# A change to a kernel

A Trainium2 kernel in Tile. Each change is traced through the code before it is run; then its result is given, and at the end why.

## The inputs

From the reference program:

~~~python
D_MODEL = 1024
BATCH = 1
SEQ = 1024
DEPTH = 1
GRID_W = 64
CTX_LEN = 256
NORM_EPS = 1e-6
RW_HEADS = 4
RW_HD = 64
RW_W = RW_HEADS * RW_HD
RW_DECAY_RANK = 64
RW_ICLR_RANK = 64
RW_GATE_RANK = 128
RW_GN_EPS = 64e-5
RW_SPLITS = [RW_W, 2 * RW_W, 3 * RW_W, 3 * RW_W + RW_DECAY_RANK, 3 * RW_W + RW_DECAY_RANK + RW_ICLR_RANK]
RW_COLS = 3 * RW_W + RW_DECAY_RANK + RW_ICLR_RANK + RW_GATE_RANK
SSM_HEADS = 8
SSM_HD = 64
SSM_W = SSM_HEADS * SSM_HD
SSM_GROUPS = 2
SSM_STATE = 64
SSM_CHUNK = 128
SSM_CONV = 3
SSM_CONV_CH = SSM_W + 2 * SSM_GROUPS * SSM_STATE
SSM_COLS = SSM_W + SSM_CONV_CH + SSM_HEADS
GLA_HEADS = 4
GLA_DK = 32
GLA_DV = 64
GLA_KW = GLA_HEADS * GLA_DK
GLA_VW = GLA_HEADS * GLA_DV
GLA_GATE_RANK = 16
GLA_TAU = 16.0
GLA_CHUNK = 64
GLA_COLS = 2 * GLA_KW + GLA_VW + GLA_GATE_RANK + GLA_VW
IN_COLS = RW_COLS + SSM_COLS + GLA_COLS
MIX_W = RW_W + SSM_W + GLA_VW
N_GROUPS = 4
EXPERTS_PER_GROUP = 4
N_EXPERTS = N_GROUPS * EXPERTS_PER_GROUP
TOP_K = 2
~~~

The reference program's inputs, by name, type and shape:

~~~text
x: float32 [1, 1024, 1024]
c: float32 [1, 1024]
ctx: float32 [1, 256, 1024]
c_ctx: float32 [1024]
ada_w: float32 [1, 1024, 6144]
ada_b: float32 [1, 6144]
norm1_g: float32 [1, 1024]
norm2_g: float32 [1, 1024]
w_in: float32 [1, 1024, 3096]
w_out: float32 [1, 1024, 1024]
rw_mu_prev: float32 [1, 1024]
rw_mu_next: float32 [1, 1024]
rw_w0: float32 [1, 2, 256]
rw_w2: float32 [1, 2, 64, 256]
rw_a0: float32 [1, 2, 256]
rw_a2: float32 [1, 2, 64, 256]
rw_g2: float32 [1, 128, 256]
rw_k_k: float32 [1, 256]
rw_k_a: float32 [1, 256]
rw_r_k: float32 [1, 256]
rw_gn_g: float32 [1, 256]
rw_gn_b: float32 [1, 256]
ssm_conv_w: float32 [1, 3, 3, 768]
ssm_conv_b: float32 [1, 768]
ssm_dt_bias: float32 [1, 2, 8]
ssm_a_log: float32 [1, 2, 8]
ssm_d: float32 [1, 8]
ssm_norm_g: float32 [1, 512]
gla_ga2: float32 [1, 2, 16, 128]
gla_gb: float32 [1, 2, 128]
gla_norm_g: float32 [1, 256]
moe_rg_w: float32 [1, 1024, 4]
moe_rg_b: float32 [1, 4]
moe_re_w: float32 [1, 1024, 16]
moe_re_b: float32 [1, 16]
moe_w1: float32 [1, 16, 1024, 512]
moe_w3: float32 [1, 16, 1024, 512]
moe_w2: float32 [1, 16, 512, 1024]
final_g: float32 [1024]
~~~

## The kernel

This version passes the check below. Parts that the changes do not touch are left out, as marked.

~~~python
import math
from contextlib import ExitStack
import concourse.bass as bass
import concourse.tile as tile
from concourse import mybir
from concourse._compat import with_exitstack
import concourse._compat as _compat
def _quiet(msg, *args, **kwargs):
    pass
_compat.warn_once_per_call_stack = _quiet
_compat.log.warn_once_per_call_stack = _quiet
F = mybir.dt.float32
FR = mybir.dt.float32r
I32 = mybir.dt.int32
U32 = mybir.dt.uint32
AF = mybir.ActivationFunctionType
OP = mybir.AluOpType
AX = mybir.AxisListType
PSUM = bass.MemoryType.PSUM
DRAM = bass.MemoryType.DRAM
D = 1024
NK = 8
TC = 256
TL = 1024
TT = TC + TL
EPS = 1e-6
KAPPA = math.exp(-0.5)
def dap(src, off, ap):
    return bass.AP(tensor=src.tensor, offset=src.offset + off, ap=ap)
def ranges(lat_only):
    r = [] if lat_only else [(0, 256)]
    return r + [(256, 768), (768, 1280)]
class Net:
    pass
def sigma(eng, out, t):
    eng.tensor_scalar(out, t, 0.5, 0.5, op0=OP.mult, op1=OP.add)
def consts(g):
    nc, P = g.nc, g.pers
    g.ident = P.tile([128, 128], F, name="ident")
    jp = P.tile([128, 128], F, name="jp")
    nc.gpsimd.iota(jp, pattern=[[1, 128]], base=0, channel_multiplier=-1, allow_small_or_imprecise_dtypes=True)
    nc.vector.tensor_scalar(g.ident, jp, 0.0, None, op0=OP.is_equal)
    g.jp = jp
    g.onesm = P.tile([128, 128], F, name="onesm")
    nc.vector.memset(g.onesm, 1.0)
    g.blk64 = P.tile([128, 128], F, name="blk64")
# ... lines 47 to 49 left out
    g.epsc = P.tile([128, 4], F, name="epsc")
# ... lines 51 to 54 left out
def params(g):
    nc, P, a = g.nc, g.pers, g.a
    rows = g.st.tile([128, 128], F, name="prow")
    rows2 = g.st.tile([128, 128], F, name="prow2")
    nc.vector.memset(rows, 0.0)
    nc.vector.memset(rows2, 0.0)
    g.col = {}
    at = [0, 0]
    def add(k, name, src, n):
        t = (rows, rows2)[k]
        g.col[name] = (k, at[k])
        nc.gpsimd.dma_start(t[at[k]:at[k] + n, :], dap(src, 0, [[128, n], [1, 128]]))
        at[k] += n
    add(0, "n1", a["norm1_g"], 8)
    add(0, "n2", a["norm2_g"], 8)
    add(0, "adab", a["ada_b"], 48)
    add(0, "mup", a["rw_mu_prev"], 8)
    add(0, "mun", a["rw_mu_next"], 8)
    add(0, "w0", a["rw_w0"], 4)
    add(0, "a0", a["rw_a0"], 4)
    add(0, "kk", a["rw_k_k"], 2)
    add(0, "ka", a["rw_k_a"], 2)
    add(0, "rk", a["rw_r_k"], 2)
    add(0, "gng", a["rw_gn_g"], 2)
    add(0, "gnb", a["rw_gn_b"], 2)
    add(0, "gb", a["gla_gb"], 2)
    add(0, "glan", a["gla_norm_g"], 2)
    add(0, "ssmn", a["ssm_norm_g"], 4)
    add(1, "cw", a["ssm_conv_w"], 54)
    add(1, "cb", a["ssm_conv_b"], 6)
    g.pc = P.tile([128, 2, 128], F, name="pc")
    ps = g.ps.tile([128, 512], F, tag="tp", name="pst")
    nc.tensor.transpose(ps[:, 0:128], rows, g.ident)
    nc.tensor.transpose(ps[:, 128:256], rows2, g.ident)
    nc.vector.tensor_copy(g.pc.rearrange("p a b -> p (a b)"), ps[:, 0:256])
    def col(name, j=0, n=1):
        k, o = g.col[name]
        return g.pc[:, k, o + j:o + j + n]
    g.c = col
    g.hb = P.tile([128, 8], F, name="hb")
    k, o = g.col["w0"]
    nc.vector.tensor_scalar(g.hb, g.pc[:, 0, o:o + 8], 0.5, None, op0=OP.mult)
    nc.vector.tensor_scalar(g.pc[:, 1, 0:60], g.pc[:, 1, 0:60], 0.5, None, op0=OP.mult)
    g.mu0 = P.tile([128, 8], F, name="mu0")
    nc.vector.scalar_tensor_tensor(g.mu0, col("mup", 0, 8), -1.0, col("mun", 0, 8), op0=OP.mult, op1=OP.subtract)
    nc.vector.tensor_scalar_add(g.mu0, g.mu0, 1.0)
def conditions(g):
    nc, P, a = g.nc, g.pers, g.a
    rows = g.st.tile([16, 128], F, name="crow")
    for j, n in enumerate(("c", "c_ctx")):
        nc.sync.dma_start(rows[8 * j:8 * j + 8, :], dap(a[n], 0, [[128, 8], [1, 128]]))
    ps = g.ps.tile([128, 512], F, tag="tp", name="pcd")
    nc.tensor.transpose(ps[:, 0:16], rows, g.ident[0:16, 0:16])
    cr = ps[:, 0:16].rearrange("p (j k) -> p k j", j=2)
    g.sg = sg = P.tile([128, 8, 2], F, name="csig")
    nc.scalar.activation(sg, cr, AF.Tanh, scale=0.5)
    sigma(nc.vector, sg, sg)
    nc.vector.tensor_mul(sg, sg, cr)
    g.cond = P.tile([128, 8, 2, 2], FR, name="cond")
    hi, lo = g.cond[:, :, 0, :], g.cond[:, :, 1, :]
    nc.vector.tensor_copy(hi, sg)
    nc.vector.tensor_sub(lo, sg, hi.bitcast(F))
    g.mods = P.tile([128, 48, 2], F, name="mods")
def ada_first(g, gr):
    nc = g.nc
    ps = g.ps.tile([128, 512], F, tag="gm", name="psa1")
    for k in range(8):
        if k % 4 == 0:
            w = g.st.tile([128, 4, 512], F, tag="aw", name="aw", bufs=3)
            nc.sync.dma_start(w, dap(g.a["ada_w"], 128 * 6144 * k + 512 * gr, [[6144, 128], [128 * 6144, 4], [1, 512]]))
        nc.tensor.matmul(ps[0:2, :], g.sg[:, k, :], w[:, k % 4, :], start=k == 0, stop=k == 7)
    row = g.st.tile([2, 512], F, name="arow", tag="arow", bufs=2)
    nc.vector.tensor_copy(row, ps[0:2, :])
    return row
def ada_first_mods(g, gr, row):
    nc = g.nc
    pt = g.ps.tile([128, 4, 2], F, tag="tp", name="psat1")
    for j in range(4):
        nc.tensor.transpose(pt[:, j], row[:, 128 * j:128 * j + 128], g.ident[0:2, 0:2])
    nc.vector.tensor_add(g.mods[:, 4 * gr:4 * gr + 4, :], pt,
                         g.c("adab", 4 * gr, 4)[:, :, None].to_broadcast([128, 4, 2]))
def ada(g, grs):
    nc = g.nc
    for gr in grs:
        ps = g.ps.tile([128, 512], F, tag="mm", name="psa")
        for j in range(4):
            c0 = 512 * gr + 128 * j
            hi, lo = load_split(g, [(c0, c0 + 128)], src=g.a["ada_w"], ncol=6144)
            o = ps[0:4, 128 * j:128 * j + 128]
            for k in range(8):
                cond = g.cond[:, k].rearrange("p q c -> p (q c)")
                nc.tensor.matmul(o, cond, hi[:, k, :], start=k == 0, stop=False)
                nc.tensor.matmul(o, cond, lo[:, k, :], start=False, stop=k == 7)
        pt = g.ps.tile([128, 4, 2, 2], F, tag="mm", name="psat")
        for j in range(4):
            row = g.wst.tile([4, 128], F, name="modrow", tag="modrow", bufs=2)
            nc.vector.tensor_copy(row, ps[0:4, 128 * j:128 * j + 128])
            nc.tensor.transpose(pt[:, j].rearrange("p q c -> p (q c)"), row, g.ident[0:4, 0:4])
        m = g.mods[:, 4 * gr:4 * gr + 4, :]
        nc.vector.tensor_add(m, pt[:, :, 0, :], g.c("adab", 4 * gr, 4)[:, :, None].to_broadcast([128, 4, 2]))
        nc.vector.tensor_add(m, m, pt[:, :, 1, :])
def rows_x(g, tls):
    nc = g.nc
    for tl in tls:
        src, r0 = (g.a["ctx"], tl * 128) if tl < 2 else (g.a["x"], (tl - 2) * 128)
        x = g.st.tile([128, D], F, tag="xt", name="xt", bufs=3)
        nc.sync.dma_start(x, dap(src, r0 * D, [[D, 128], [1, D]]))
        rs = g.st.tile([128, 1], F, tag="rs", name="rs", bufs=4)
        sq = g.st.tile([128, D], F, tag="rsq", name="rsq", bufs=1)
        nc.scalar.activation(sq, x, AF.Square, accum_out=rs)
        nc.scalar.activation(rs, rs, AF.Sqrt, scale=1.0 / D, bias=g.epsc[:, 0:1])
        nc.vector.reciprocal(rs, rs)
        nc.vector.tensor_scalar(x, x, rs, None, op0=OP.mult)
        for hf in range(2):
            pt = g.ps.tile([128, 4, 128], F, tag="mm", name="pth")
            for j in range(4):
                nc.tensor.transpose(pt[:, j, :], x[:, (4 * hf + j) * 128:(4 * hf + j + 1) * 128], g.ident)
            dst = g.xT[:, 4 * hf:4 * hf + 4, tl * 128:(tl + 1) * 128]
            if hf:
                nc.scalar.activation(dst, pt, AF.Copy)
            else:
                nc.vector.tensor_copy(dst, pt)
def norm1(g, ks):
    nc, P = g.nc, g.pers
    n, k0 = len(ks), ks[0]
    gs = P.tile([128, n, 2], F, name=f"gs1{k0}")
    nc.vector.scalar_tensor_tensor(gs, g.mods[:, 8 + k0:8 + k0 + n, :], 1.0,
                                   g.c("n1", k0, n)[:, :, None].to_broadcast([128, n, 2]), op0=OP.add, op1=OP.mult)
    for k in ks:
        for t, st in ((slice(0, TC), 1), (slice(TC, TT), 0)):
            x, hi = g.xT[:, k, t], g.hhi[:, k, t]
            s, b = gs[:, k - k0, st:st + 1], g.mods[:, k, st:st + 1]
            nc.scalar.activation(hi, x, AF.Identity, scale=s, bias=b)
            nc.vector.tensor_scalar(x, x, s, b, op0=OP.mult, op1=OP.add)
            (nc.gpsimd if k % 3 == 2 else nc.vector).tensor_sub(g.hlo[:, k, t], x, hi.bitcast(F))
def load_split(g, cols, src=None, ncol=3096, into=None):
    nc = g.nc
    src = g.a["w_in"] if src is None else src
    n = sum(b - a for a, b in cols)
    raw = g.wst.tile([128, 8, 128], F, tag="wraw", name="wraw", bufs=2)[:, :, 0:n]
    if into is None:
        hi = g.wst.tile([128, 8, 128], FR, tag="whi", name="whi", bufs=2)[:, :, 0:n]
        lo = g.wst.tile([128, 8, 128], FR, tag="wlo", name="wlo", bufs=2)[:, :, 0:n]
    else:
        hi, lo = into
    o = 0
    for a, b in cols:
        nc.sync.dma_start(raw[:, :, o:o + b - a], dap(src, a, [[ncol, 128], [128 * ncol, 8], [1, b - a]]))
        o += b - a
    nc.scalar.activation(hi, raw, AF.Copy)
    g.nsplit = getattr(g, "nsplit", 0) + 1
    (nc.gpsimd if g.nsplit % 2 else nc.vector).tensor_sub(lo, raw, hi.bitcast(F))
    return hi, lo
def mm3(nc, ps, whi, wlo, xhi, xlo):
    for k in range(8):
        nc.tensor.matmul(ps, whi(k), xhi(k), start=k == 0, stop=False)
        nc.tensor.matmul(ps, whi(k), xlo(k), start=False, stop=False)
        nc.tensor.matmul(ps, wlo(k), xhi(k), start=False, stop=k == 7)
def proj_ct(g, cols, lat_only, evac):
    hi, lo = load_split(g, cols)
    n = sum(b - a for a, b in cols)
    for t0, t1 in ranges(lat_only):
        ps = g.ps.tile([128, 512], F, tag="mm", name="psi")
        mm3(g.nc, ps[0:n, 0:t1 - t0], lambda k: hi[:, k, :], lambda k: lo[:, k, :],
            lambda k: g.hhi[:, k, t0:t1], lambda k: g.hlo[:, k, t0:t1])
        evac(ps, t0, t1)
def rw_proj(g, j):
    nc = g.nc
    lat_only = j in (0, 1, 7)
    u = g.tmp.tile([128, 1284], F, tag="u", name="u", bufs=1)
    for z in (0, 257, 1282):
        nc.gpsimd.memset(u[:, z:z + 1], 0.0)
    def evac(ps, t0, t1):
        o = 1 if t0 == 0 else 2
        nc.scalar.activation(u[:, t0 + o:t1 + o], ps[:, 0:t1 - t0], AF.Copy)
    proj_ct(g, [(128 * j, 128 * j + 128)], lat_only, evac)
    if j in (0, 1):
        g.rv = g.tmp.tile([128, 2, TT], F, tag="rv", name="rv", bufs=1)
    if j == 2:
        g.k2 = g.tmp.tile([128, 2, TT], F, tag="k2", name="k2", bufs=1)
    if j < 6:
        out = g.k2[:, j % 2] if j in (2, 3) else g.rv[:, j // 4]
    else:
        out = g.tmp.tile([128, TT], F, tag="wa", name="wa", bufs=1)
# ... lines 239 to 249 left out
SEGS = [(0, 256, (0, 0))] + [(256 + 256 * i, 256, (4 + 4 * i, 16 - 4 * i)) for i in range(4)]
HS = [slice(0, 64), slice(64, 128)]
def chunks(t):
    return t.rearrange("p (c t) -> p c t", t=64)
def flip(v, d):
    return v[:, ::-1, ::-1] if d else v
def rw_consts(g):
    nc, P = g.nc, g.pers
    g.wa2 = P.tile([128, 2, 256], F, name="wa2")
    nc.sync.dma_start(g.wa2[0:64], dap(g.a["rw_w2"], 0, [[256, 64], [64 * 256, 2], [1, 256]]))
    nc.sync.dma_start(g.wa2[64:128], dap(g.a["rw_a2"], 0, [[256, 64], [64 * 256, 2], [1, 256]]))
    g.g2 = P.tile([128, 256], F, name="g2")
    nc.sync.dma_start(g.g2, dap(g.a["rw_g2"], 0, [[256, 128], [1, 256]]))
    g.m01 = P.tile([128, 256], F, name="m01")
    nc.gpsimd.memset(g.m01, 1.0)
    nc.gpsimd.memset(chunks(g.m01)[:, :, 0:1], 0.0)
    g.mG = P.tile([128, 128], F, name="mG")
    for p0, c0, thr, op in ((0, 0, 0.0, OP.is_gt), (64, 0, -64.0, OP.is_gt), (0, 64, 64.0, OP.is_ge),
                            (64, 64, 0.0, OP.is_ge)):
        nc.vector.tensor_scalar(g.mG[p0:p0 + 64, c0:c0 + 64], g.jp[p0:p0 + 64, c0:c0 + 64], thr, None, op0=op)
    g.PC = P.tile([128, 4, 20], F, name="PC")
    g.PCx = P.tile([128, 20, 4, 2], F, name="PCx")
    nc.gpsimd.memset(g.PCx, 0.0)
    g.xD = g.dram.tile([128, 20, 512], F, name="xD")
    g.bktD = g.dram.tile([128, 20, 512], F, name="bktD")
    g.mrD = g.dram.tile([128, 20, 512], F, name="mrD")
    g.rD = g.dram.tile([128, 20, 256], F, name="rD")
    g.mabD = g.dram.tile([2, 128, 20, 128], F, name="mabD")
    g.sD = g.dram.tile([2, 128, 20, 128], F, name="sD")
    g.vtD = g.dram.tile([20, 64, 512], F, name="vtD")
    g.bvD = g.dram.tile([2, 128, TL], F, name="bvD")
    g.gtD = g.dram.tile([2, 128, TL], F, name="gtD")
    z = P.tile([32, 32], F, name="z32")
    nc.gpsimd.memset(z, 0.0)
    for b in range(2):
        for h in range(2):
            nc.sync.dma_start(g.sD[b, 64 * h + 32:64 * h + 64].rearrange("s p (d t) -> s (p d) t", d=2)[:, :, 0:32],
                              z[:, None, :].to_broadcast([32, 40, 32]))
def rw_norm(g, b, k):
    nc = g.nc
    kk = g.tmp.tile([128, TT], F, tag="kk", name="kk", bufs=1)
    nc.vector.tensor_scalar(kk, k, g.c("kk", b), None, op0=OP.mult)
    sqs = []
    for (t0, t1), tag in zip(ranges(False), ("AR", "AR", "BK")):
        n = t1 - t0
        sq = g.tmp.tile([128, 512], F, tag=tag, name="sqn", bufs=2)[:, 0:n]
        nc.scalar.activation(sq, kk[:, t0:t1], AF.Square)
        ps = g.ps.tile([128, 512], F, tag="tp", name="pskk")
# ... lines 298 to 302 left out
def rw_seg(g, b, s, r, k, v, wa, kk):
    nc = g.nc
    t0, n, pos = SEGS[s]
    T = lambda tag, bufs=2, w=256: g.tmp.tile([128, w], F, tag=tag, name=tag, bufs=bufs)
# ... lines 307 to 309 left out
    for d in range(2):
# ... lines 311 to 317 left out
        pt = g.ps.tile([128, 4, 128], F, tag="tp", name="ptv")
# ... lines 319 to 323 left out
        ps = g.ps.tile([128, 2, 256], F, tag="tp", name="psl")
# ... lines 325 to 360 left out
        G = T("G", 2, 1024).rearrange("p (c h t) -> p c h t", h=2, t=128)[:, 0:nch]
        for h in range(2):
            for c0 in range(0, nch, 4):
                pg = g.ps.tile([128, 4, 128], F, tag="gm", name="psg")
# ... lines 365 to 377 left out
        for c0 in range(0, nch, 4):
            pt = g.ps.tile([128, 4, 128], F, tag="gm", name="ptb")
# ... lines 380 to 383 left out
def rw_bonus(g, b, r, k, v):
    nc = g.nc
    for t0 in (0, 256, 512, 768):
        tt = slice(TC + t0, TC + t0 + 256)
        rk = g.tmp.tile([128, 256], F, tag="cum", name="rk", bufs=2)
        nc.vector.scalar_tensor_tensor(rk, r[:, tt], g.c("rk", b), k[:, tt], op0=OP.mult, op1=OP.mult)
        pb = g.ps.tile([128, 512], F, tag="tp", name="pbo")
        nc.tensor.matmul(pb[:, 0:256], g.blk64, rk, start=True, stop=True)
        bv = g.tmp.tile([128, 256], F, tag="cex", name="bv", bufs=2)
        nc.vector.tensor_mul(bv, pb[:, 0:256], v[:, tt])
        nc.sync.dma_start(g.bvD[b, :, t0:t0 + 256], bv)
def rw_gate(g, gl):
    nc = g.nc
    for b in range(2):
        for t0 in (0, 256, 512, 768):
            pg = g.ps.tile([128, 512], F, tag="tp", name="pgt")
            nc.tensor.matmul(pg[:, 0:256], g.g2[:, 128 * b:128 * b + 128], gl[:, TC + t0:TC + t0 + 256], start=True, stop=True)
            gt = g.tmp.tile([128, 256], F, tag="cum", name="gt", bufs=2)
            nc.scalar.activation(gt, pg[:, 0:256], AF.Copy)
            nc.sync.dma_start(g.gtD[b, :, t0:t0 + 256], gt)
def rw_inverse(g, bs, p0, p1):
    nc, W = g.nc, g.tmp
    U = 2 * (p1 - p0)
    NU = U * len(bs)
    n = 4 * NU
    m = n // 2
    Dm = W.tile([128, 32, 32], F, tag="Dm", name="Dm", bufs=1)
# ... lines 411 to 414 left out
    at = lambda w, h, i: (w * 2 + h) * NU + i * U
# ... lines 416 to 420 left out
    tmp = W.tile([128, 256], F, tag="sq", name="Dt", bufs=2)
# ... lines 422 to 427 left out
    DT = W.tile([128, 32, 32], F, tag="t2", name="DT", bufs=1)
    nc.vector.tensor_copy(DT[0:m], Dm[0:m].rearrange("p s t -> p t s"))
    dtD = g.dram.tile([m, 32, 32], F, tag="dtD", name="dtD", bufs=2)
    s2D = g.dram.tile([m, 32, 32], F, tag="s2D", name="s2D", bufs=2)
# ... lines 432 to 438 left out
    t1 = W.tile([128, 32, 32], F, tag="t1", name="t1", bufs=1)[:, 0:NU]
    t2 = W.tile([128, 32, 32], F, tag="t2", name="t2", bufs=1)[:, 0:NU]
# ... lines 441 to 446 left out
    for i0 in range(0, NU, 16):
        px = g.ps.tile([128, 16, 32], F, tag="gm", name="px")
        p2 = g.ps.tile([128, 16, 32], F, tag="gm", name="px2")
# ... lines 450 to 460 left out
def rw_step(g, p):
    nc = g.nc
    T = g.rw
    cd = T.tile([128, 2048], F, tag="cd", name="cd", bufs=2)
    X = cd[:, 0:512].rearrange("p (q h t) -> p q h t", q=4, h=2)
    BKT = cd[:, 512:1024].rearrange("p (q t) -> p q t", q=4)
    S = cd[:, 1024:1280].rearrange("p (b d t) -> p b d t", b=2, d=2)
    nc.sync.dma_start(cd[:, 0:512], g.xD[:, p])
    nc.sync.dma_start(S.rearrange("p b d t -> p b (d t)"), g.sD[:, :, p].rearrange("b s t -> s b t"))
    uv = T.tile([128, 4, 2, 64], F, tag="uv", name="uv", bufs=3)
    Z = T.tile([128, 4, 2, 64], F, tag="Z", name="Z", bufs=3)
    for h in range(2):
        o = HS[1 - h]
        src = g.vtD[p].rearrange("t (q h c) -> t q h c", q=4, h=2)[:, :, h, :]
# ... lines 475 to 480 left out
    if p < 19:
        nc.sync.dma_start(cd[:, 512:1024], g.bktD[:, p])
        g.Zd = T.tile([128, 4, 2, 64], F, tag="Zd", name="Zd", bufs=1)
        nc.gpsimd.tensor_mul(g.Zd, Z, g.PCx[:, p, :, :, None].to_broadcast([128, 4, 2, 64]))
    pa = g.ps.tile([128, 4, 64], F, tag="ch", name="pa")
# ... lines 486 to 488 left out
    rh = T.tile([128, 4, 64], F, tag="rh", name="rh", bufs=2)
    nc.vector.tensor_copy(rh, pa)
    pb = g.ps.tile([128, 4, 64], F, tag="ch", name="pb")
# ... lines 492 to 496 left out
    if p < 19:
        g.pz = g.ps.tile([128, 4, 64], F, tag="ch", name="pz")
# ... lines 499 to 503 left out
    MR = cd[:, 1280:1792].rearrange("p (q h t) -> p q h t", q=4, h=2)
    R = cd[:, 1792:2048].rearrange("p (q t) -> p q t", q=4)
    nc.sync.dma_start(cd[:, 1280:1792], g.mrD[:, p])
    nc.sync.dma_start(cd[:, 1792:2048], g.rD[:, p])
    py = g.ps.tile([128, 2, 2, 64], F, tag="rg", name="py")
# ... lines 509 to 515 left out
    if p == 4:
        g.y = T.tile([128, 2, TL], F, tag="y", name="y")
# ... lines 518 to 523 left out
def rw_finish(g):
    nc = g.nc
    T = lambda: g.rw.tile([128, 2048], F, tag="cd", name="fw", bufs=2).rearrange("p (i t) -> p i t", i=2)
    for b in range(2):
# ... lines 528 to 531 left out
        for t0 in (0, 512):
            ts = slice(t0, t0 + 512)
            pm = g.ps.tile([128, 512], F, tag="ch", name="pm")
# ... lines 535 to 538 left out
        for t0 in (0, 512):
            pv = g.ps.tile([128, 512], F, tag="ch", name="pv")
# ... lines 541 to 552 left out
def plain_proj(g, name, c0, lat_only, silu):
    nc = g.nc
    d = g.sp[name] = g.dram.tile([128, TT], F, tag="sp_" + name, name="sp_" + name)
    def evac(ps, t0, t1):
        n = t1 - t0
        o = g.tmp.tile([128, 512], F, tag="o2", name="po", bufs=2)[:, 0:n]
        nc.scalar.activation(o, ps[:, 0:n], AF.Copy, scale=0.5 if silu else 1.0)
        if silu:
            half_silu(g, o, n)
        nc.sync.dma_start(d[:, t0:t1], o)
    proj_ct(g, [(c0, c0 + 128)], lat_only, evac)
def half_silu(g, o, n):
    t = g.tmp.tile([128, 512], F, tag="o3", name="th", bufs=2)[:, 0:n]
    g.nc.scalar.activation(t, o, AF.Tanh)
    g.nc.vector.scalar_tensor_tensor(o, t, 1.0, o, op0=OP.add, op1=OP.mult)
def z_proj(g, j):
    plain_proj(g, f"z{j}", 1024 + 128 * j if j < 4 else 2840 + 128 * (j - 4), True, True)
def qk_proj(g, j):
    plain_proj(g, "qk"[j], 2312 + 128 * j, j == 0, False)
def conv_proj(g, j):
    nc = g.nc
    lat_only = j == 5
    gr = g.tmp.tile([128, 1284], F, tag="u", name="gr", bufs=1)[:, 0:1188].rearrange("p (r c) -> p r c", c=66)
    gc = g.tmp.tile([128, 258], F, tag="gc", name="gc", bufs=1)
    for e in (gr[:, 0, :], gr[:, 17, :], gr[:, :, 0], gr[:, :, 65], gc[:, 0:1], gc[:, 257:258]):
        nc.gpsimd.memset(e, 0.0)
    def evac(ps, t0, t1):
        if t0 == 0:
            nc.scalar.activation(gc[:, 1:257], ps[:, 0:256], AF.Copy)
        else:
            r = 1 + (t0 - TC) // 64
            nc.scalar.activation(gr[:, r:r + 8, 1:65], ps.rearrange("p (r c) -> p r c", c=64), AF.Copy)
    proj_ct(g, [(1536 + 128 * j, 1664 + 128 * j)], lat_only, evac)
    d = g.sp[f"x{j}"] = g.dram.tile([128, TT], F, tag=f"sp_x{j}", name=f"sp_x{j}")
    w = lambda tap: g.c("cw", 6 * tap + j)
    def conv(t0, t1, src, taps):
        out = g.tmp.tile([128, 512], F, tag="o2", name="co", bufs=2)[:, 0:t1 - t0]
        o = out.rearrange("p (r c) -> p r c", c=64) if t0 else out
        nc.scalar.activation(o, src(1, 1), AF.Identity, scale=w(4), bias=g.c("cb", j))
        for dy, dx in taps:
            nc.vector.scalar_tensor_tensor(o, src(dy, dx), w(3 * dy + dx), o, op0=OP.mult, op1=OP.add)
        half_silu(g, out, t1 - t0)
        nc.sync.dma_start(d[:, t0:t1], out)
# ... lines 596 to 600 left out
def tc_proj(g):
    nc = g.nc
    g.vgD = g.dram.tile([10, 128, 280], F, name="vgD")
    hi = g.tmp.tile([128, 8, 280], FR, tag="rv", name="thi", bufs=1)
    lo = g.tmp.tile([128, 8, 280], FR, tag="k2", name="tlo", bufs=1)
    o = 0
    for a, b in ((2568, 2696), (2696, 2824), (2824, 2840), (2304, 2312)):
        load_split(g, [(a, b)], into=(hi[:, :, o:o + b - a], lo[:, :, o:o + b - a]))
        o += b - a
    for tl in range(10):
        ts = slice(128 * tl, 128 * tl + 128)
        ps = g.ps.tile([128, 512], F, tag="mm", name="pst")
        mm3(nc, ps[:, 0:280], lambda k: g.hhi[:, k, ts], lambda k: g.hlo[:, k, ts], lambda k: hi[:, k, :],
            lambda k: lo[:, k, :])
        v = g.tmp.tile([128, 280], F, tag="o2", name="vgo", bufs=2)
        nc.vector.tensor_copy(v, ps[:, 0:280])
        nc.sync.dma_start(g.vgD[tl], v)
def gla_consts(g):
    nc, P = g.nc, g.pers
    g.ga2 = P.tile([16, 2, 128], F, name="ga2")
    nc.sync.dma_start(g.ga2, dap(g.a["gla_ga2"], 0, [[128, 16], [16 * 128, 2], [1, 128]]))
    g.mA = P.tile([128, 2, 64], I32, name="mA")
    f = g.st.tile([128, 2, 64], F, name="mAf")
    for i in range(2):
        o = slice(64 * i, 64 * i + 64)
        nc.vector.tensor_scalar(f[o, 0], g.jp[o, 64 * i:64 * i + 64], 0.0, None, op0=OP.is_ge)
        nc.vector.tensor_scalar(f[o, 1], g.jp[o, 64 * i:64 * i + 64], 0.0, None, op0=OP.is_le)
    nc.vector.tensor_copy(g.mA, f)
def gla_states(g):
    nc = g.nc
    W = g.gl
    glT = W.tile([16, TT], F, name="glT")
    for tl in range(10):
        pt = g.ps.tile([128, 512], F, tag="gl", name="ptg")
        nc.tensor.transpose(pt[0:16, 0:128], g.vg[:, tl, 256:272], g.ident)
        nc.scalar.activation(glT[:, 128 * tl:128 * tl + 128], pt[0:16, 0:128], AF.Copy)
    T = lambda tag, bufs=1: W.tile([128, 512], F, tag=tag, name=tag, bufs=bufs)
    g.gq = [W.tile([128, 3, TL], F, name=f"gq{d}") for d in range(2)]
    g.gS = W.tile([128, 2, 20, 64], F, name="gS")
    sc = 32 ** -0.5
    la = W.tile([128, 2, TT], F, tag="la", name="la")
    for d in range(2):
        for t0, t1 in ranges(False):
            ps = g.ps.tile([128, 512], F, tag="gl", name="pgz")
# ... lines 645 to 652 left out
    for d in range(2):
# ... lines 654 to 657 left out
        for t0, t1 in ranges(False)[:1] + ranges(True)[::1 - 2 * d]:
# ... lines 659 to 667 left out
            tot = W.tile([128, 8], F, tag="tot", name="tot", bufs=2)
# ... lines 669 to 684 left out
            for tl in tls:
                pt = g.ps.tile([128, 512], F, tag="gl", name="ptk")
                nc.tensor.transpose(pt[:, 0:128], ke[:, 128 * tl - t0:128 * tl - t0 + 128], g.ident)
                kt = W.tile([128, 128], F, tag="ke", name="ke", bufs=2)
                nc.scalar.activation(kt, pt[:, 0:128], AF.Copy)
                for i in (0, 1)[::1 - 2 * d]:
# ... lines 691 to 694 left out
                    pk = g.ps.tile([128, 64], F, tag="gl", name="pkv")
# ... lines 696 to 700 left out
def gla_out(g):
    nc = g.nc
    W = g.gl
    for gr in range(2):
        att = W.tile([128, 2 * TT], F, tag="la", name="att", bufs=1)
        asum = att[:, 0:1024].rearrange("p (h j t) -> p h j t", h=4, j=4)
        for h in range(4):
            hs = slice(32 * h, 32 * h + 32)
            ps = g.ps.tile([128, 2, 4, 64], F, tag="gl", name="pat")
# ... lines 710 to 721 left out
        for hp in range(2):
            oT = W.tile([128, 512], F, tag="oT", name="oT", bufs=2)
            for i in range(2):
                po = g.ps.tile([128, 4, 64], F, tag="gl", name="po")
# ... lines 726 to 739 left out
        for hp in range(2):
            sq = W.tile([128, 512], F, tag=("mn", "cum")[hp], name="gsq", bufs=1)
            nc.scalar.activation(sq, oTs[hp], AF.Square)
            pn = g.ps.tile([128, 512], F, tag="gl", name="pn")
# ... lines 744 to 747 left out
        for hp in range(2):
            sq, oT = sqs[hp][0], oTs[hp]
            rr = W.tile([128, 512], F, tag=("q", "k")[hp], name="rr", bufs=1)
# ... lines 751 to 755 left out
def ssd_consts(g):
    nc, P = g.nc, g.pers
    g.dskip = P.tile([128, 4], F, name="dskip")
    for h in range(2):
        nc.sync.dma_start(g.dskip[HS[h]], dap(g.a["ssm_d"], h, [[0, 64], [2, 4]]))
    bc = P.tile([128, 2, 16], F, name="ssbc")
# ... lines 762 to 764 left out
    g.nea = P.tile([128, 2, 8], F, name="nea")
    nc.scalar.activation(g.nea.rearrange("p d h -> p (d h)"), bc[:, 1], AF.Exp)
    nc.vector.tensor_scalar(g.nea, g.nea, -1.0, None, op0=OP.mult)
    g.mT = P.tile([128, 4, 128], F, name="mT")
    for i, op in enumerate((OP.is_ge, OP.is_le, OP.is_lt, OP.is_gt)):
        nc.vector.tensor_scalar(g.mT[:, i, :], g.jp, 0.0, None, op0=op)
def ssd_dt(g):
    nc, W = g.nc, g.sd
    n = 160
    T = lambda name: W.tile([128, 2, 10, 8], F, tag=name, name=name)
# ... lines 775 to 786 left out
    m = W.tile([128, 160], I32, tag="srs", name="dm")
# ... lines 788 to 797 left out
    for d in range(2):
        ps = g.ps.tile([128, 4, 128], F, tag="sd", name="psd")
# ... lines 800 to 806 left out
    g.dec = W.tile([128, 2, 10, 4], F, tag="dec", name="dec")
    for h in range(2):
        nc.vector.tensor_copy(g.dec[HS[h]], tot[HS[h], :, :, 4 * h:4 * h + 4])
    g.mL = W.tile([128, 2, 8, 128], F, tag="mL", name="mL")
# ... lines 811 to 813 left out
def ssd_states(g):
    nc, W = g.nc, g.sd
    g.xr = g.dram.tile([10, 128, 512], F, tag="sxr", name="sxr")
    g.st = W.tile([128, 2, 8, 256], F, tag="st", name="st")
    sc = W.tile([128, 2, 2, 256], F, tag="E", name="sc", bufs=1)
    for tl in range(10):
        ts = slice(128 * tl, 128 * tl + 128)
        xt = W.tile([128, 5, 128], F, tag="xt2", name="xt", bufs=2)
        for j in range(5):
            nc.sync.dma_start(xt[:, j, :], g.sp[f"x{j}"][:, ts])
        pt = g.ps.tile([128, 4, 128], F, tag="sd", name="ptx")
        for j in range(4):
            nc.tensor.transpose(pt[:, j, :], xt[:, j, :], g.ident)
        x = W.tile([128, 8, 64], F, tag="x", name="x", bufs=2)
# ... lines 828 to 830 left out
        pb = g.ps.tile([128, 512], F, tag="sd", name="ptB")
        nc.tensor.transpose(pb[:, 0:128], xt[:, 4, :], g.ident)
        B = W.tile([128, 128], F, tag="B", name="B", bufs=2)
        nc.vector.tensor_copy(B, pb[:, 0:128])
        ps = g.ps.tile([128, 2, 256], F, tag="sd", name="pss")
        for d in range(2):
            xs = W.tile([128, 8, 64], F, tag=f"A{d}", name="xs", bufs=1)
# ... lines 838 to 842 left out
    for d in range(2):
        order = list(range(10)) if d == 0 else [1, 0] + list(range(9, 1, -1))
        acc = None
        for i, tl in enumerate(order):
            own = sc[:, d, tl, :] if tl < 2 else g.st[:, d, tl - 2, :]
            if i == 0:
                acc = W.tile([128, 256], F, tag="sacc", name="sacc", bufs=3)
                nc.gpsimd.tensor_copy(acc, own)
                continue
            if i < 9:
                nxt = W.tile([128, 256], F, tag="sacc", name="sacc", bufs=3)
# ... lines 854 to 859 left out
def ssd_out(g):
    nc, W = g.nc, g.sd
    for tl in range(2, 10):
        ts = slice(128 * tl, 128 * tl + 128)
        xt = W.tile([128, 6, 128], F, tag="xt2", name="xt2", bufs=2)
        for j in range(6):
            nc.sync.dma_start(xt[:, j, :], g.sp[f"x{j}"][:, ts])
        zt = W.tile([128, 4, 128], F, tag="zt", name="zt", bufs=1)
        for j in range(4):
            nc.sync.dma_start(zt[:, j, :], g.sp[f"z{j}"][:, ts])
        x = W.tile([128, 8, 64], F, tag="x", name="x2", bufs=2)
        nc.sync.dma_start(x.rearrange("p h c -> p (h c)"), g.xr[tl])
        A = [W.tile([128, 8, 128], F, tag=f"A{d}", name=f"A{d}", bufs=1) for d in range(2)]
# ... lines 873 to 875 left out
        E = W.tile([128, 8, 128], F, tag="E", name="E", bufs=1)
        for q in range(2):
            pe = g.ps.tile([128, 4, 128], F, tag="sd", name="pe")
# ... lines 879 to 885 left out
        pc = [g.ps.tile([128, 128], F, tag="sd", name="pcb") for gr in range(2)]
        po = [g.ps.tile([128, 2, 4, 64], F, tag="sd", name="pyo") for gr in range(2)]
        yo = W.tile([128, 8, 64], F, tag="yo", name="yo", bufs=1)
        for gr in range(2):
# ... lines 890 to 895 left out
            t2 = W.tile([128, 2, 4, 64], F, tag="t2", name="t2", bufs=1)
# ... lines 897 to 900 left out
        if tl in (2, 6):
            yzs = W.tile([128, 4, 512], F, tag="yz", name="yz", bufs=1)
            sqs = W.tile([128, 512], F, tag="sqs", name="sqs", bufs=1)
        tk = slice(128 * ((tl - 2) % 4), 128 * ((tl - 2) % 4) + 128)
        yz = yzs[:, :, tk]
        for j in range(4):
            py = g.ps.tile([128, 128], F, tag="sd", name="pyd")
# ... lines 908 to 913 left out
        sq = W.tile([128, 4, 128], F, tag="ssq", name="ssq", bufs=1)
# ... lines 915 to 919 left out
        pn = g.ps.tile([128, 512], F, tag="sd", name="pnn")
# ... lines 921 to 926 left out
def outproj_consts(g):
    nc, W = g.nc, g.op
    P = g.pers
    g.xnt = W.tile([128, D], F, name="xn")
    g.woh = W.tile([128, 8, D], FR, name="woh")
    g.wol = W.tile([128, 8, D], FR, name="wol")
    G = W.tile([128, D], F, tag="ox", name="grow", bufs=2)
    for hf in range(2):
        pg = g.ps.tile([128, 4, 128], F, tag="ch", name="pgr")
        for j in range(4):
            dg = W.tile([128, 128], F, tag="dg", name="dg", bufs=2)
# ... lines 938 to 940 left out
    for k in range(8):
        w = W.tile([128, D], F, tag="wraw", name="wraw", bufs=2)
# ... lines 943 to 946 left out
    g.gs2 = P.tile([128, 8], F, name="gs2")
    nc.vector.scalar_tensor_tensor(g.gs2, g.mods[:, 32:40, 0], 1.0, g.c("n2", 0, 8), op0=OP.add, op1=OP.mult)
    g.rwt = rw = W.tile([128, 8, 20], F, name="rw")
    nc.sync.dma_start(rw[:, :, 0:4], dap(g.a["moe_rg_w"], 0, [[4, 128], [512, 8], [1, 4]]))
    nc.sync.dma_start(rw[:, :, 4:20], dap(g.a["moe_re_w"], 0, [[16, 128], [2048, 8], [1, 16]]))
    g.rb = rb = W.tile([128, 20], F, name="rb")
    nc.sync.dma_start(rb[:, 0:4], dap(g.a["moe_rg_b"], 0, [[0, 128], [1, 4]]))
    nc.sync.dma_start(rb[:, 4:20], dap(g.a["moe_re_b"], 0, [[0, 128], [1, 16]]))
    pr = g.ps.tile([128, 512], F, tag="ch", name="prb")
    for k in range(8):
        sh = W.tile([128, 128], F, tag="dg", name="shb", bufs=2)
# ... lines 958 to 962 left out
def outproj(g):
    nc, W, P, rw, rb = g.nc, g.op, g.pers, g.rwt, g.rb
    g.lgt = P.tile([128, 8, 20], F, name="lgt")
    g.x1d = g.dram.tile([8, 128, D], F, tag="x1d", name="x1d")
    g.xnD = g.dram.tile([TL, D], F, name="xnD")
    for tl in range(8):
        ts = slice(128 * tl, 128 * tl + 128)
        x = W.tile([128, D], F, tag="ox", name="ox", bufs=2)
        nc.sync.dma_start(x, dap(g.a["x"], tl * 128 * D, [[D, 128], [1, D]]))
        mx = W.tile([128, 8, 128], F, tag="mx", name="mx", bufs=2)
        nc.sync.dma_start(mx, g.mixD[:, :, ts].rearrange("j p t -> p j t"))
        mh = W.tile([128, 8, 128], FR, tag="mh", name="mh", bufs=2)
        ml = W.tile([128, 8, 128], FR, tag="ml", name="ml", bufs=2)
        nc.scalar.activation(mh, mx, AF.Copy)
        nc.vector.tensor_sub(ml, mx, mh.bitcast(F))
        xt = W.tile([128, 8, 128], F, tag="oxt", name="oxt", bufs=1)
        for hf in range(2):
            ps = g.ps.tile([128, 512], F, tag="ch", name="pso")
# ... lines 981 to 983 left out
            pt = g.ps.tile([128, 4, 128], F, tag="sd", name="pto")
# ... lines 985 to 989 left out
        rs = W.tile([128, 1], F, tag="ors", name="ors", bufs=2)
# ... lines 991 to 995 left out
        pl = g.ps.tile([128, 128], F, tag="rg", name="pl")
        for k in range(8):
            nc.tensor.matmul(pl[0:20, :], rw[:, k, :], xt[:, k, :], start=k == 0, stop=k == 7)
        lt = W.tile([20, 128], F, tag="olt", name="olt", bufs=2)
        nc.vector.tensor_copy(lt, pl[0:20, :])
        pt = g.ps.tile([128, 512], F, tag="sd", name="ptl")
        nc.tensor.transpose(pt[:, 0:20], lt, g.ident[0:20, 0:20])
        nc.vector.scalar_tensor_tensor(g.lgt[:, tl, :], pt[:, 0:20], rs, rb, op0=OP.mult, op1=OP.add)
CAPS = [192, 160, 152, 148, 148, 144, 144, 144, 144, 140, 136, 116, 112, 100, 96, 96]
GBASE = [0]
for _i in range(0, 16, 4):
    GBASE.append(-(-(GBASE[-1] + sum(CAPS[_i:_i + 4])) // 128) * 128)
BASE = [GBASE[_i // 4] + sum(CAPS[_i // 4 * 4:_i]) for _i in range(16)]
OVF = GBASE[4]
NB = OVF // 128
NT = NB + 32
BF = mybir.dt.bfloat16
def route(g):
    nc, W, P = g.nc, g.rt, g.pers
    V = nc.vector
    T = lambda name, *sh, dt=F: W.tile([128] + list(sh), dt, tag=name, name=name)
    ps = lambda name: g.ps.tile([128, 512], F, tag="mm", name=name)
    it = g.it128
    gl, el = g.lgt[:, :, 0:4], g.lgt[:, :, 4:20]
    def first_max(x, n, name):
        m, i, oh = T(name + "m", 8), T(name + "i", 8), T(name + "o", 8, n)
        itn = it[:, None, 0:n].to_broadcast([128, 8, n])
        V.tensor_reduce(m, x, axis=AX.X, op=OP.max)
        V.tensor_tensor(out=oh, in0=x, in1=m[:, :, None].to_broadcast([128, 8, n]), op=OP.is_lt)
        V.scalar_tensor_tensor(oh, oh, 64.0, itn, op0=OP.mult, op1=OP.add)
        V.tensor_reduce(i, oh, axis=AX.X, op=OP.min)
        V.tensor_tensor(out=oh, in0=itn, in1=i[:, :, None].to_broadcast([128, 8, n]), op=OP.is_equal)
        return m, i, oh
    gm, gi, goh = first_max(gl, 4, "g")
# ... lines 1030 to 1041 left out
    M = T("M", 8, 16, dt=BF)
# ... lines 1043 to 1072 left out
    pt = ps("pt")
    nc.tensor.matmul(pt[:, 0:16], g.onesm[0:16, :], rk[0:16], start=True, stop=True)
    g.tab = P.tile([1, 16], I32, name="tabi")
# ... lines 1076 to 1099 left out
    A = T("A", 16, 128, dt=BF)
    V.tensor_tensor(out=A, in0=it[:, None, :].to_broadcast([128, 16, 128]),
                    in1=slf[:, :, None].to_broadcast([128, 16, 128]), op=OP.is_equal)
    def blocks(b0, n):
        Bf = T(f"Bf{b0}", 16, n, dt=BF)
        B = T(f"B{b0}", 16, 2, n, dt=BF)
        V.tensor_tensor(out=Bf, in0=it[:, None, b0:b0 + n].to_broadcast([128, 16, n]),
                        in1=shf[:, :, None].to_broadcast([128, 16, n]), op=OP.is_equal)
        for q in range(2):
            V.tensor_mul(B[:, :, q, :], Bf, g.idp[:, q, :, None].to_broadcast([128, 16, n]))
        return B
# ... lines 1111 to 1117 left out
    g.toki = P.tile([128, NB], I32, name="toki")
    V.tensor_scalar(g.toki, rw, 1.0, None, op0=OP.subtract)
    V.tensor_scalar(g.toki, g.toki, 1023, None, op0=OP.bitwise_and)
    g.rowD = g.dram.tile([NT, 128], I32, name="rowD")
# ... lines 1122 to 1138 left out
    g.ovt = P.tile([1, 33], I32, name="ovt")
# ... lines 1140 to 1146 left out
    g.wt = P.tile([128, 8, 2], F, name="wt")
# ... lines 1148 to 1154 left out
def route_consts(g):
    nc, P = g.nc, g.pers
    g.it128 = P.tile([128, 128], F, name="it128")
    nc.gpsimd.iota(g.it128, pattern=[[1, 128]], base=0, channel_multiplier=0, allow_small_or_imprecise_dtypes=True)
    g.ip = P.tile([128, 1], F, name="ip")
    nc.gpsimd.iota(g.ip, pattern=[[0, 1]], base=0, channel_multiplier=1, allow_small_or_imprecise_dtypes=True)
    g.dump = P.tile([128, 128], F, name="dump")
    nc.gpsimd.iota(g.dump, pattern=[[1, 128]], base=2049, channel_multiplier=0, allow_small_or_imprecise_dtypes=True)
    r, h = g.st.tile([128, 2, 8], I32, name="idr"), g.st.tile([128, 2, 16], I32, name="idh")
# ... lines 1164 to 1166 left out
    g.idp = P.tile([128, 2, 16], F, name="idp")
    nc.vector.tensor_copy(g.idp, h)
    g.oneb, g.mb = P.tile([128, 128], BF, name="oneb"), P.tile([128, 128], BF, name="mb")
    nc.vector.memset(g.oneb, 1.0)
    nc.vector.tensor_copy(g.mb, g.mT[:, 3, :])
    cb = g.st.tile([16, 2, 16], F, name="capf")
# ... lines 1173 to 1176 left out
    g.capc = P.tile([16, 2], F, name="capc")
    nc.vector.tensor_reduce(g.capc, cb, axis=AX.X, op=OP.add)
def gather(g, hT, c0, m, idx):
    nc, W = g.nc, g.ex
    xr = W.tile([128, D], F, tag="xr", name="xr", bufs=3)
    nc.gpsimd.indirect_dma_start(out=xr[0:m, :], out_offset=None, in_=g.xnD,
                                 in_offset=bass.IndirectOffsetOnAxis(ap=idx[0:m], axis=0))
    for hf in range(2):
        pt = g.ps.tile([128, 4, 128], F, tag="tp", name="pte")
# ... lines 1186 to 1195 left out
def expert(g, e, hT, s0, n, idx, X):
    nc, W = g.nc, g.ex
    w1, w3 = (X.tile([128, 8, 512], F, tag=x, name=x) for x in ("w1", "w3"))
    w2 = g.ex1.tile([128, 4, D], F, tag="w2", name="w2", bufs=2)
    for w, src in ((w1, "moe_w1"), (w3, "moe_w3")):
        nc.sync.dma_start(w, g.a[src][0, bass.ds(e, 1)].rearrange("o (k p) f -> p (o k) f", p=128))
    nc.sync.dma_start(w2, g.a["moe_w2"][0, bass.ds(e, 1)].rearrange("o (k p) f -> p (o k) f", p=128))
    hid = W.tile([128, 4, 192], F, tag="hid", name="hid", bufs=2)
    for f in range(4):
        fs = slice(128 * f, 128 * f + 128)
        p1 = g.ps.tile([128, 192], F, tag="mm", name="p1")
        p3 = g.ps.tile([128, 192], F, tag="mm", name="p3")
# ... lines 1208 to 1212 left out
    yT = W.tile([128, 8, 192], F, tag="yT", name="yT", bufs=2)
    for k in range(8):
        p = g.ps.tile([128, 192], F, tag="mm", name="p2")
# ... lines 1216 to 1219 left out
    for c0 in range(0, n, 128):
        m = min(128, n - c0)
        yr = W.tile([128, D], F, tag="yr", name="yr", bufs=2)
        for hf in range(2):
            pt = g.ps.tile([128, 4, 128], F, tag="tp", name="pty")
# ... lines 1225 to 1230 left out
def moe(g, gr):
    nc = g.nc
    SP = mybir.EngineType.SP
    hT = g.ex.tile([128, 8, 656], F, tag="hT", name="hT", bufs=2)
    b0 = GBASE[gr]
    used = sum(CAPS[4 * gr:4 * gr + 4])
    for c0 in range(0, used, 128):
        i = (b0 + c0) // 128
        gather(g, hT, c0, min(128, used - c0), g.toki[:, i:i + 1])
    for r in range(4 * gr, 4 * gr + 4):
        e = nc.values_load(g.tab[0:1, r:r + 1], engines=[SP], min_val=0, max_val=15)
        def idx():
            t = g.ex.tile([128, 2], I32, tag="idx", name="idx", bufs=3)
            nc.sync.dma_start(t, dap(g.rowD, BASE[r], [[1, 128], [128, 2]]))
            return t
        expert(g, e, hT, BASE[r] - b0, CAPS[r], idx, (g.ex, g.ex1)[r % 2])
def moe_rest(g):
    nc, tc = g.nc, g.tc
    E = mybir.EngineType
    n = nc.values_load(g.ovt[0:1, 32:33], min_val=0, max_val=32)
    with tc.For_i(0, n, 1) as j:
        e = nc.values_load(g.ovt[0:1, bass.ds(j, 1)], engines=[E.SP], min_val=0, max_val=15)
        ix = g.ex.tile([128, 2], I32, tag="ovi", name="ovi", bufs=1)
        nc.sync.dma_start(ix[:, 0:1], g.rowD[bass.ds(j + NB, 1)].rearrange("o p -> p o"))
        nc.vector.tensor_scalar(ix[:, 1:2], ix[:, 0:1], 1023, None, op0=OP.bitwise_and)
        hT = g.ex.tile([128, 8, 656], F, tag="hT", name="hTo", bufs=2)
        gather(g, hT, 0, 128, ix[:, 1:2])
        expert(g, e, hT, 0, 128, lambda: ix, g.ex1)
def final_loads(g):
    nc = g.nc
    g.fg = g.ex.tile([128, D], F, tag="xr", name="fg", bufs=3)
    nc.sync.dma_start(g.fg, dap(g.a["final_g"], 0, [[0, 128], [1, D]]))
    g.x1 = []
    for h, tag in enumerate(("w1", "w3")):
        t = g.ex.tile([128, 4, D], F, tag=tag, name="x1")
        nc.sync.dma_start(t, g.x1d[4 * h:4 * h + 4].rearrange("t p c -> p t c"))
        g.x1 += [t[:, i] for i in range(4)]
def final(g):
    nc = g.nc
    for tl in range(8):
        x = g.x1[tl]
        if tl % 2 == 0:
            if tl % 4 < 2:
                yy = g.ex.tile([128, 2, 2, D], F, tag="hT", name="yy", bufs=2)
            else:
                yy = g.ex1.tile([128, 2, 2, D], F, tag="w2", name="yy", bufs=2)
# ... lines 1277 to 1281 left out
        rs = g.ex.tile([128, 1], F, tag="frs", name="frs", bufs=2)
# ... lines 1283 to 1285 left out
        nc.vector.scalar_tensor_tensor(o, x, rs, g.fg, op0=OP.mult, op1=OP.mult)
        nc.scalar.dma_start(dap(g.out, tl * 128 * D, [[D, 128], [1, D]]), o)
_INS = ["x", "c", "ctx", "c_ctx", "ada_w", "ada_b", "norm1_g", "norm2_g", "w_in", "w_out", "rw_mu_prev", "rw_mu_next",
        "rw_w0", "rw_w2", "rw_a0", "rw_a2", "rw_g2", "rw_k_k", "rw_k_a", "rw_r_k", "rw_gn_g", "rw_gn_b", "ssm_conv_w",
# ... lines 1290 to 1292 left out
def block_kernel(ctx, tc, a, out, dbg=None):
# ... lines 1294 to 1297 left out
    pool = lambda name, **k: tc.tile_pool(name=name, bufs=1, **k)
# ... lines 1299 to 1301 left out
    class Banks:
        def __init__(self, **banks):
            self.banks = banks
        def __enter__(self):
            self.cm = pool("ps", space=PSUM)
            self.pool = self.cm.__enter__()
            g.ps = self
        def __exit__(self, *e):
            return self.cm.__exit__(*e)
        def tile(self, shape, dt, tag, name):
            return self.pool.tile(shape, dt, tag=tag, name=name, bufs=self.banks[tag])
    g.mixD = g.dram.tile([8, 128, TL], F, name="mixD")
    with Banks(mm=4, tp=2, gm=2):
        consts(g)
        with pool("hp") as g.hp, pool("wst") as g.wst:
            g.hhi = g.hp.tile([128, 8, TT], FR, name="hhi")
            g.hlo = g.hp.tile([128, 8, TT], FR, name="hlo")
            with pool("st") as g.st:
                conditions(g)
                g.xT = g.st.tile([128, 8, TT], F, name="xT")
                rows = {}
                for i, gr in enumerate((0, 2, 1, 3)):
                    rows_x(g, range(3 * i, min(10, 3 * i + 3)))
                    rows[gr] = ada_first(g, gr)
                    if i == 0:
                        params(g)
                    if i:
                        ada_first_mods(g, gr, rows[gr])
                    if i == 1:
                        ada_first_mods(g, 0, rows[0])
# ... lines 1332 to 1337 left out
            with pool("tmp") as g.tmp:
                wa = rw_proj(g, 6)
                rest = [(z_proj, j) for j in range(6)] + [(qk_proj, j) for j in range(2)]
                conv = [(conv_proj, j) for j in range(6)]
                mods = list(range(4, 12))
                def fill(jobs, n):
                    for f, j in jobs[:n]:
                        f(g, j)
                        if mods and g.nsplit % 2:
                            ada(g, [mods.pop(0)])
                    del jobs[:n]
                for b in range(2):
# ... lines 1350 to 1359 left out
                tc_proj(g)
                ada(g, mods)
    with Banks(ch=2, rg=1, sd=3, gl=2):
        with pool("gl") as g.gl:
            g.vg = g.gl.tile([128, 10, 280], F, name="vg")
# ... lines 1365 to 1377 left out
    g.yD = g.dram.tile([2048 + 128, D], F, name="yD")
    with Banks(mm=5, tp=3):
        with pool("ex") as g.ex:
            with pool("rt") as g.rt:
# ... lines 1382 to 1388 left out
def kernel(**inputs):
# ... lines 1390 to 1392 left out
    from concourse.bass_utils import run_bass_kernel_spmd as _run
    nc = _bacc.Bacc("TRN2", target_bir_lowering=False, num_devices=1)
    arrays, args = {}, {}
    for name in _INS:
        a = _np.ascontiguousarray(inputs[name])
        arrays[f"in_{name}_dram"] = a
        args[name] = nc.dram_tensor(f"in_{name}_dram", a.shape, mybir.dt.from_np(a.dtype), kind="ExternalInput").ap()
    out = nc.dram_tensor("out_0_dram", (1, TL, D), F, kind="ExternalOutput").ap()
# ... lines 1401 to 1405 left out
~~~

## The check

Each version is built for the chip and then run in the instruction-level simulator with its race detector on. The run must end, and the outputs must be finite and agree with the reference within bounds. A version can fail by a data race, a semaphore race, a deadlock, NaN or inf, wrong values, a read of memory that it has not written, or a refusal by the build. The simulator fills memory that was never written with NaN and refuses most reads of bytes that still belong to an earlier tile. Tile gives a tile its slot at its first write; tiles of one tag take their slots in the order in which the code first writes them, while other ready work may be reordered; a deadlock over slots is found when the kernel is built.

## Change 1, to the kernel above

~~~diff
--- before.py
+++ after.py
@@ -110,10 +110,6 @@
     nc.scalar.activation(sg, cr, AF.Tanh, scale=0.5)
     sigma(nc.vector, sg, sg)
     nc.vector.tensor_mul(sg, sg, cr)
-    g.cond = P.tile([128, 8, 2, 2], FR, name="cond")
-    hi, lo = g.cond[:, :, 0, :], g.cond[:, :, 1, :]
-    nc.vector.tensor_copy(hi, sg)
-    nc.vector.tensor_sub(lo, sg, hi.bitcast(F))
     g.mods = P.tile([128, 48, 2], F, name="mods")
 def ada_first(g, gr):
     nc = g.nc
@@ -123,12 +119,12 @@
             w = g.st.tile([128, 4, 512], F, tag="aw", name="aw", bufs=3)
             nc.sync.dma_start(w, dap(g.a["ada_w"], 128 * 6144 * k + 512 * gr, [[6144, 128], [128 * 6144, 4], [1, 512]]))
         nc.tensor.matmul(ps[0:2, :], g.sg[:, k, :], w[:, k % 4, :], start=k == 0, stop=k == 7)
-    row = g.st.tile([2, 512], F, name="arow", tag="arow", bufs=2)
+    row = g.st.tile([2, 512], F, name="arow", tag="arow", bufs=1)
     nc.vector.tensor_copy(row, ps[0:2, :])
     return row
-def ada_first_mods(g, gr, row):
-    nc = g.nc
-    pt = g.ps.tile([128, 4, 2], F, tag="tp", name="psat1")
+def ada_mods(g, gr, row, tag):
+    nc = g.nc
+    pt = g.ps.tile([128, 4, 2], F, tag=tag, name="psat")
     for j in range(4):
         nc.tensor.transpose(pt[:, j], row[:, 128 * j:128 * j + 128], g.ident[0:2, 0:2])
     nc.vector.tensor_add(g.mods[:, 4 * gr:4 * gr + 4, :], pt,
@@ -138,21 +134,13 @@
     for gr in grs:
         ps = g.ps.tile([128, 512], F, tag="mm", name="psa")
         for j in range(4):
-            c0 = 512 * gr + 128 * j
-            hi, lo = load_split(g, [(c0, c0 + 128)], src=g.a["ada_w"], ncol=6144)
-            o = ps[0:4, 128 * j:128 * j + 128]
+            w = g.wst.tile([128, 8, 128], F, tag="wraw", name="wada", bufs=2)
+            nc.sync.dma_start(w, dap(g.a["ada_w"], 512 * gr + 128 * j, [[6144, 128], [128 * 6144, 8], [1, 128]]))
             for k in range(8):
-                cond = g.cond[:, k].rearrange("p q c -> p (q c)")
-                nc.tensor.matmul(o, cond, hi[:, k, :], start=k == 0, stop=False)
-                nc.tensor.matmul(o, cond, lo[:, k, :], start=False, stop=k == 7)
-        pt = g.ps.tile([128, 4, 2, 2], F, tag="mm", name="psat")
-        for j in range(4):
-            row = g.wst.tile([4, 128], F, name="modrow", tag="modrow", bufs=2)
-            nc.vector.tensor_copy(row, ps[0:4, 128 * j:128 * j + 128])
-            nc.tensor.transpose(pt[:, j].rearrange("p q c -> p (q c)"), row, g.ident[0:4, 0:4])
-        m = g.mods[:, 4 * gr:4 * gr + 4, :]
-        nc.vector.tensor_add(m, pt[:, :, 0, :], g.c("adab", 4 * gr, 4)[:, :, None].to_broadcast([128, 4, 2]))
-        nc.vector.tensor_add(m, m, pt[:, :, 1, :])
+                nc.tensor.matmul(ps[0:2, 128 * j:128 * j + 128], g.sg[:, k, :], w[:, k, :], start=k == 0, stop=k == 7)
+        row = g.wst.tile([2, 512], F, tag="arow", name="arow", bufs=1)
+        nc.vector.tensor_copy(row, ps[0:2, :])
+        ada_mods(g, gr, row, "mm")
 def rows_x(g, tls):
     nc = g.nc
     for tl in tls:
@@ -1319,16 +1307,12 @@
             with pool("st") as g.st:
                 conditions(g)
                 g.xT = g.st.tile([128, 8, TT], F, name="xT")
-                rows = {}
                 for i, gr in enumerate((0, 2, 1, 3)):
                     rows_x(g, range(3 * i, min(10, 3 * i + 3)))
-                    rows[gr] = ada_first(g, gr)
+                    row = ada_first(g, gr)
                     if i == 0:
                         params(g)
-                    if i:
-                        ada_first_mods(g, gr, rows[gr])
-                    if i == 1:
-                        ada_first_mods(g, 0, rows[0])
+                    ada_mods(g, gr, row, "tp")
                 for k in (0, 4):
                     norm1(g, range(k, k + 4))
                 rw_consts(g)
~~~

### Trace

1. The diff in order.
   - `conditions`: removes `g.cond` (FR, [128,8,2,2], pool `pers`) with its copy and subtract.
   - `ada_first`: `arow` in pool `st` goes from bufs=2 to bufs=1.
   - `ada_first_mods` becomes `ada_mods(g, gr, row, tag)`, with the PSUM tag passed in and the name `psat`.
   - `ada`: `load_split` and the FR matmul pairs give way to one fp32 tile `wada` (tag `wraw`, bufs=2), one matmul per k into `ps[0:2, ...]`, a [2,512] row in `wst` (tag `arow`, bufs=1), and `ada_mods(..., "mm")`.
   - `block_kernel`: the `rows` dict goes; `ada_mods(g, gr, row, "tp")` runs in every trip.

2. Removed names. The printed readers of `g.cond` were two lines of the old `ada`, both removed. The printed callers of `ada_first_mods` are replaced in the last hunk. Left-out lines cannot be searched. `g.sg` is `P.tile([128, 8, 2], F, name="csig")` with P = `g.pers`, so it is not in pool `st` and outlives it. Its last write is `nc.vector.tensor_mul(sg, sg, cr)`, before any `ada`. No later printed line writes it, so the late reads get the complete silu value.

3. First-stage loop, by hand, order 0, 2, 1, 3.
   - Trip i=0: `rows_x` tiles 0-2, `ada_first(0)` fills the row, `params(g)` defines `g.c` and writes `g.pc`, then `ada_mods(0)` reads `g.c("adab", 0, 4)`. Does the early call read `adab` before it exists? `params` comes between `ada_first` and `ada_mods`, and its writes to `g.pc` precede that read in the code, so Tile records the dependency. `params` later scales `g.pc[:, 1, 0:60]`, which is table 1; `adab` is in table 0, at column 16.
   - Trip i=1: gr=2 writes mods 8..11. Trip i=2: gr=1 writes 4..7. Trip i=3: gr=3 writes 12..15.
   - `norm1` then reads mods 0..7 and 8..15; all four groups are written.

4. Single slot of `arow` in `st`. Could the second row need the slot while a later instruction still has to read the first? Row 0's readers are the four transposes in `ada_mods(0)`, written in trip 0. Row 2's first write is the `tensor_copy` in trip 1. The old code read row 0 in trip 1 after row 2 had been written, which needed two slots; the new code has no such overlap. The copy in trip 1 waits for the release of row 0, whose readers depend only on earlier work (`params`, a `tp` slot). No cycle forms.

5. PSUM slots in that stage. `psa1` uses `gm` (2), and `pst` and `psat` use `tp` (2). `pcd` is read by the tanh and the multiply in `conditions`, then is free. `pst` is read by one `tensor_copy`. `psat` is read by its add. Each holder ends without needing a newer `tp` tile.

6. New weight load in `ada`, gr=4, j=0: offset 2048, pattern [[6144,128],[786432,8],[1,128]] into [128,8,128]. The element at (p,k,c) is row 128k+p, column 2048+c, the indexing that `load_split` made with ncol=6144. Last case, gr=11, j=3: offset 5632+384=6016, row 1023, column 6016+127=6143, the last element of a 1024 x 6144 matrix. In bounds, all 4096 bytes per partition written. The tile has the shape and tag of `raw`, so `wraw` does not grow.

7. `wraw` sharing. Tiles of `load_split` and `ada` alternate in two slots. `wada` is read by eight matmuls, and its release waits for them. In gr=4 four tiles pass: j=2 waits for j=0's matmuls, which need only `ps` and `g.sg`. No waiter depends on a later tile.

8. Matmul operands. Stationary `g.sg[:, k, :]` is [128,2] fp32, moving `w[:, k, :]` is [128,128] fp32, output is 2 partitions by 128 columns of fp32. Both are F, contraction 128, as in `ada_first`. Does j=1's `start=True` destroy j=0? The Trainium skill's page "PSUM — Partial Sum Buffer" says that the first matmul clears the written bits of the whole bank in that quadrant but not the data. Group j=0 has ended with k=7 before j=1 starts, so no accumulation is lost. After j=3 all 512 columns of partitions 0 and 1 hold sums. The bank is 2048 bytes, fully used.

9. Evacuation. `nc.vector.tensor_copy(row, ps[0:2, :])` reads exactly those bytes, PSUM to SBUF. Transposes take `row[:, 128j:128j+128]` ([2,128]) against `g.ident[0:2, 0:2]` into `pt[:, j]` ([128,2]), fp32. For j=0..3 all of `pt`'s eight columns are written. The add takes one PSUM tensor, `pt`, and one SBUF tensor, and writes mods 16..19 for gr=4 up to 44..47 for gr=11. The old code's second add, for the low part of the condition, has no counterpart: the full fp32 value is now multiplied directly. Values move only at rounding level.

10. Slots of `mm` (4) and `wst` `arow` (1). `ps` takes a slot, then `pt`. `ps` is released by the copy; `pt` needs one more slot while projection tiles drain by their own evacuations. The single `arow` is released by the four transposes, before the next group's copy in code order. No cycle.

11. `g.nsplit`. Does the fill condition `if mods and g.nsplit % 2` change? The old `ada` added 4 per group, the new adds 0; parity after each projection is equal. The same fills happen, and the engine alternation in `load_split` is equal too. `nsplit` exists at the first test, since `rw_proj(g, 6)` calls `load_split`. Leftover groups run in `ada(g, mods)` before the pools close, so mods 32..39 for `outproj_consts` are written.

12. Space. `pers` loses 128 bytes per partition, `st` loses 2048. `wst` loses two `modrow` slots of 512 and gains 2048, a net +1024. With `tmp` open the total grows by 896 bytes. The tags of `tmp` are partly in left-out lines of `rw_seg` and others, so the total cannot be formed; the growth is small.

13. Ordering across engines: every new write-read pair is on pool tiles (DMA to PE, PE to DVE, DVE to PE, PE to DVE), where Tile places the semaphores. No bank is shared by two live tiles.

14. Weighing: no fault was found. The riskiest new access is the one-slot `arow` across trips, closed by `ada_mods(g, gr, row, "tp")` standing before the next `ada_first`. The next risk is the 896 bytes beside `tmp`. The forecast is a pass, with the space refusal as the remaining doubt.

Verdict before the run: it passes the check (chance of passing: 89 in 100).

### Result

The version passed the check.

## Why change 1 passed

A near version deadlocked:

~~~text
DeadlockException: Deadlock detected!
Tile wraw_1635 (needed by I-1638, InstDMACopy from kernel.py::190) is waiting for a slot of tag 'wraw' (without tag= or offset=, a tile's tag is its name) of pool 'wst' (bufs=2); all of that tag's slots are held by wraw_775, wraw_841.
Tile arow_281 (needed by I-282, InstTensorCopy from kernel.py::123) is waiting for a slot of tag 'arow' (without tag= or offset=, a tile's tag is its name) of pool 'st' (bufs=1); all of that tag's slots are held by arow_174.
[cut]
~~~

From that version to this one:

~~~diff
--- before.py
+++ after.py
@@ -1308,14 +1308,10 @@
                 conditions(g)
                 g.xT = g.st.tile([128, 8, TT], F, name="xT")
-                rows = {}
                 for i, gr in enumerate((0, 2, 1, 3)):
                     rows_x(g, range(3 * i, min(10, 3 * i + 3)))
-                    rows[gr] = ada_first(g, gr)
+                    row = ada_first(g, gr)
                     if i == 0:
                         params(g)
-                    if i:
-                        ada_mods(g, gr, rows[gr], "tp")
-                    if i == 1:
-                        ada_mods(g, 0, rows[0], "tp")
+                    ada_mods(g, gr, row, "tp")
                 for k in (0, 4):
                     norm1(g, range(k, k + 4))
~~~

The place most likely to break is `arow` in pool `st`, cut to `bufs=1`. The line `ada_mods(g, gr, row, "tp")` now stands in every trip, after `params(g)` in trip 0. Row 0's four transposes are therefore written before the next `ada_first` writes its row, so that copy waits only on work that can finish.

The near version differs only in `block_kernel`. It filled `rows[0]`, then in trip 1 filled `rows[2]`, called `ada_mods` for 2, and only then for 0. Its message says `arow_281`, needed by the `InstTensorCopy`, waits while `arow_174` holds the single slot. Those are likely the rows of groups 2 and 0. Row 0 is freed by the transposes into its own `psat`, whose first write must follow that of group 2's `psat` under tag `tp`; group 2's transposes read the row that has no slot. That closes the cycle. The `wraw_1635` wait is likely downstream: the held raw tiles are split into `whi` and `wlo` tiles, whose slots are freed by projections that need `norm1`, which needs the mods.

The rule comes from the message and the stated slot behaviour: one slot serves in code order, so all readers of a tile must be able to run before the next tile of that tag. The old kernel had the late reader too, and `bufs=2` protected it.

On a chip. No chip run of this version is shown, and a pass in the simulator leaves that open.

The trace in hindsight. The forecast was right. Step 4 decided it: it places row 0's readers in trip 0 and says that the old order "needed two slots", which the near version's message bears out. Step 2's "two lines of the old `ada`" fits the two matmuls that read `g.cond` through the view `cond = g.cond[:, k].rearrange(...)`, but its list of readers leaves out the `tensor_sub` in `conditions`, which read `hi.bitcast(F)` and is removed too. The other recounted figures hold: last weight column 6143, mods 0 to 15 and 16 to 47, and 1024 - 128 = 896 bytes of growth. The result settles the space doubt of step 12, whose total rested on left-out lines, and the slot order of steps 7 and 10 for the builder.

To carry over. When a change cuts a tag to one buffer, check that every reader of each tile stands in the code before the next tile of that tag is written, and that none of them needs a slot of another tag behind work on that next tile.
